# A change to a kernel

A Trainium2 kernel in raw Bass. Each change is traced through the code before it is run; then its result is given, and at the end why.

## The inputs

From the reference program:

~~~python
D_MODEL = 1024
BATCH = 1
SEQ = 512
DEPTH = 2
DEC_BATCH = 8
DEC_SEQ = 8
PAST_LEN = 4096
PAGE_SIZE = 128
N_MIXERS = 2
N_LAYERS_A = (DEPTH + 1) // 2
N_LAYERS_B = DEPTH // 2
PLE_DIM = 256
CONV_W = 4
D_RNN = 1536
N_BLOCKS_A = 6
BLOCK_A = D_RNN // N_BLOCKS_A
LRU_C = 8.0
INNER_M = 2 * D_MODEL
N_HEADS_M = 4
HEAD_DIM_M = INNER_M // N_HEADS_M
QKV_BLOCK = 4
N_QKV_BLOCKS = INNER_M // QKV_BLOCK
CHUNK_M = 64
D_FF = ((8 * D_MODEL + 3 * 256 - 1) // (3 * 256)) * 256
EPS = 1e-6
kernel_name = "hybrid_rglru_mlstm_decoder_step"
~~~

The reference program's inputs, by name, type and shape:

~~~text
x_prompt: float32 [1, 512, 1024]
x_sample: float32 [8, 8, 1024]
state_rglru_conv: float32 [1, 8, 3, 1536]
state_rglru_h: float32 [1, 8, 1536]
state_mlstm_conv: float32 [1, 8, 3, 2048]
state_mlstm_C: float32 [1, 8, 4, 512, 512]
state_mlstm_n: float32 [1, 8, 4, 512]
state_mlstm_m: float32 [1, 8, 4]
p_prompt: float32 [2, 1, 512, 256]
p_sample: float32 [2, 8, 8, 256]
norm_mix: float32 [2, 1024]
norm_ffn: float32 [2, 1024]
norm_final: float32 [1024]
rg_w_in: float32 [1, 1024, 3072]
rg_conv_w: float32 [1, 4, 1536]
rg_conv_b: float32 [1, 1536]
rg_w_r: float32 [1, 6, 256, 256]
rg_b_r: float32 [1, 1536]
rg_w_i: float32 [1, 6, 256, 256]
rg_b_i: float32 [1, 1536]
rg_lambda: float32 [1, 1536]
rg_w_out: float32 [1, 1536, 1024]
ml_w_in: float32 [1, 1024, 4096]
ml_conv_w: float32 [1, 4, 2048]
ml_conv_b: float32 [1, 2048]
ml_w_q: float32 [1, 512, 4, 4]
ml_w_k: float32 [1, 512, 4, 4]
ml_w_v: float32 [1, 512, 4, 4]
ml_w_gates: float32 [1, 6144, 8]
ml_b_gates: float32 [1, 8]
ml_norm: float32 [1, 2048]
ml_w_out: float32 [1, 2048, 1024]
ffn_w_up: float32 [2, 1024, 5632]
ffn_w_down: float32 [2, 2816, 1024]
ple_w_proj: float32 [2, 256, 1024]
ple_w_gate: float32 [2, 1024, 1024]
ple_b_gate: float32 [2, 1024]
~~~

## The kernel

This version passes the check below. Parts that the changes do not touch are left out, as marked.

~~~python
import itertools
from contextlib import ExitStack, contextmanager
import concourse.bass as bass
from concourse import mybir
F32 = mybir.dt.float32
F32R = mybir.dt.float32r
ALU = mybir.AluOpType
ACT = mybir.ActivationFunctionType
ds = bass.ds
P = 128
D_MODEL, SEQ, DEC_B, DEC_S = 1024, 512, 8, 8
N_STOK = DEC_B * DEC_S
# ... lines 13 to 27 left out
WSCAN = SEQ + DEC_B * HSEG
NEG = -1.0e30
TOTAL = 484
RING = 4
FIRST = 1
UNITS = 8
CSLOTS = 6
HALVES = 2 * UNITS * HEADS
FORMS = {"11": (0, 0, 0), "12": (0, 1, 0), "22": (0, 1, 1), "s3": (0, 0, 1), "s1": (1, 0, 0), "s2": (1, 1, 0), "s4": (1, 2, 0)}
PRODUCTS = [("11", "x11"), ("12", "x21"), ("s2", "t2"), ("s3", "t3"), ("s1", "t1"), ("s4", "x22"), ("22", "t4")]
T_FORMS = ("t1", "t2", "t3", "t4")
UP_JOBS = [(g, j) for g, (_, gn) in enumerate(GROUPS) for j in range(gn // 2)]
FFN_SLABS = sum(8 * (gn // 2) + 4 * (gn // 2) for _, gn in GROUPS)
FFN_FIRST = (84, 84 + FFN_SLABS + 20 + 96)
GROUP_FIRST = [sum(12 * (gn // 2) for _, gn in GROUPS[:g]) for g in range(len(GROUPS))]
def seven(g, j):
    return g > 0 or j > 1
SEVEN_JOBS = [gj for gj in UP_JOBS if seven(*gj)]
def seven_first(layer, g, j):
    return FFN_FIRST[layer] + GROUP_FIRST[g] + 8 * j
SUM_SLABS = {seven_first(layer, g, j) + k + 1 for layer in range(2) for g, j in SEVEN_JOBS for k in range(4)}
LAYER_SUM_SLABS = 4 * len(SEVEN_JOBS)
SEVEN_STARTS = [(2, 0, 1, 3, 6, 4, 5, 7), (7, 0, 1, 6, 5, 2, 3, 4), (0, 4, 5, 6, 7, 1, 2, 3)]
FIRST_ORDER = [(0, 1, 2, 3, 4, 5, 6), (0, 1, 2, 3, 4, 5, 6), (0, 3, 4, 5, 1, 2, 6)]
DOWN_BANKS = [((0, 1, 6, 7), (2, 3, 4, 5)), ((0, 1, 6, 7), (2, 3, 4, 5))]
def seven_number(layer, g, j):
    return layer * len(SEVEN_JOBS) + SEVEN_JOBS.index((g, j))
def seven_banks(g, j):
    a, b, c, d, e, f, k, x = SEVEN_STARTS[g]
    for _ in range(j - (2 if g == 0 else 0)):
        a, b, c, d, e, f, k, x = d, f, k, e, x, b, c, a
    return (a, b, c, d, e, f, k), (tuple(sorted((x, a))), (b, c))
HI_SLOTS, LO_SLOTS, RAW_SLOTS = (0, 1), (2, 3), (4, 5)
STATES_STORED = [16 * (1 + len(range(slot, HALVES, CSLOTS))) for slot in range(CSLOTS)]
UNIT_BANKS = (4, 5, 6, 7)
VECS_LOADED = 16 * 7
ROWS_LOADED = 16 * 8
STATE_JOBS = 2
RG_N = 6
RG_SLABS = 10 * RG_N
DVE_SLABS = 4 * (RG_N - 1)
OUT_SLABS = (11, 1, 6, 6)
OUT_AHEAD = (5, 1, 6, 6)
def rg_slabs(s):
    return 0 if s == 0 else 10 * s - 2
def xb_use(s):
    return 2 * s if s else 1
def g_use(s):
    return 2 * s + 1
def r_use(b):
    return 2 * b + 2
# ... lines 79 to 86 stand in the diff
        return [("v0", (4,)), ("v1", (5,)), ("v2", (6,)), ("v3", (7,)), ("v4", (0,)), ("qt", UNIT_BANKS), ("gates", (2, 3)),
                ("qs", (1,)), ("gate_rows", (2, 3)), ("kt", UNIT_BANKS), ("ks", (0,)), ("vs", (4, 5)), ("sc0", (2,)), ("st", (6, 7)), ("sc13", (3,)),
                ("cols", (0,)), ("sel0", (1,)), ("sel2", (0,)), ("sc2s", (1,)), ("u0", UNIT_BANKS),
                ("r0", (2,)), ("r1", (3,)), ("r2", (1,)), ("r3", (2,)), ("pv0", (3,)), ("u1", UNIT_BANKS), ("pv1", (1,))] \
            + [(name, {"ds": (2,), "pv2": (3,), "pv3": (1,), "den": (3,), "cp0": (1,), "hp": (3,), "cp1": (2,), "cp2": (2,), "cn": (1,),
# ... lines 92 to 98 stand in the diff
DONE = {(h, name): i + 1 for i, (h, name, _) in enumerate(PIECES)}
DIAG_USED = [max(DONE[h, name] for name in ("v4", "qt", "qs", "kt", "ks", "vs")) for h in range(HEADS)]
def at(h, name):
    return BANKS[h, name][0]
FREED = {(h, name, b): sum(b in banks for _, _, banks in PIECES[:i + 1])
         for i, (h, name, own) in enumerate(PIECES) for b in own}
PROBS_AT = [0, 512, 896, 1152, 1280]
TOKEN_TILES = [(i * P, min(P, T - i * P)) for i in range(-(-T // P))]
class Tally:
    looped = None
    def __init__(self, step=1):
        self.step, self.at, self.k, self.j, self.per = step, 0, 0, None, 0
    def adv(self, n=1):
        if self.j is None:
            assert Tally.looped is None, "a tally that the loop doesn't know"
            self.at += n
        else:
            self.k += n
        return self.now()
    def now(self):
        if self.j is None or not self.per:
            return (self.at + self.k) * self.step
        return self.j * (self.per * self.step) + (self.at + self.k) * self.step
def is_zero(count):
    return isinstance(count, int) and count == 0
@contextmanager
def loop(eng, n, per):
    with eng.Fori(0, n) as j:
        Tally.looped = per
        for t, p in per.items():
            t.j, t.per, t.k = j, p, 0
        yield j
        for t, p in per.items():
            assert t.k == p, (t.k, p)
            t.j, t.k, t.at = None, 0, t.at + p * n
        Tally.looped = None
def hybrid_trunk(nc, I, O):
    ctx = ExitStack()
    with ctx:
        def sb_in(stack, name, shape, dt=F32):
            return stack.enter_context(nc.sbuf_tensor(name, shape, dt))
        def sb(name, shape, dt=F32):
            return sb_in(ctx, name, shape, dt)
        credits = {}
        def sem(name, credit=0):
            s = ctx.enter_context(nc.semaphore(name))
            credits[id(s)] = credit
            return s
        waits_passed = {}
        def give_credit(eng, *sems):
            for s in sems:
# ... lines 150 to 227 left out
        with ExitStack() as p0:
# ... lines 229 to 232 left out
            XC_HI, XC_LO = sb_in(p0, "XC_HI", [P, 2, T], F32R), sb_in(p0, "XC_LO", [P, 2, T], F32R)
# ... lines 234 to 314 left out
        ps = ctx.enter_context(nc.psum_tensor("ps", [P, 8, 512], F32))
# ... lines 316 to 327 left out
        act_step, dve_step, pool_step = sem("act_step"), sem("dve_step"), sem("pool_step")
# ... lines 329 to 356 left out
        piece_done = sem("piece_done")
# ... lines 358 to 400 left out
        def _(sp):
# ... lines 402 to 496 left out
            def ple(layer):
                for m in range(4):
                    slab(w_slab(I["ple_w_proj"][layer], 0, slice(m * 256, m * 256 + 256)))
                with loop(sp, 2, {lo_t: 8}) as j:
                    for m in range(2):
                        for k in range(4):
                            slab(w_slab(I["ple_w_gate"][layer], k, ds(j * 512 + m * 256, 256)))
# ... lines 504 to 518 left out
            with loop(sp, 4, {lo_t: 8}) as j:
                for m in range(2):
                    for k in range(4):
                        slab(w_slab(ml_in, k, ds(j * 512 + m * 256, 256)))
# ... lines 523 to 544 left out
            def spread_rows(h):
                for name in ("den", "ds"):
                    bank = at(h - 1, name)
                    sp.wait_ge(bank_freed[bank], FREED[h - 1, name, bank])
                sp.wait_ge(piece_done, DONE[h - 1, "ds"])
# ... lines 550 to 579 left out
            for g in range(2):
# ... lines 581 to 583 left out
                with loop(sp, 2, {lo_t: 8}) as j:
                    for m in range(2):
                        for k in range(4):
                            slab(w_slab(ml_out, 4 * g + k, ds(j * 512 + m * 256, 256)))
# ... lines 588 to 617 left out
        def _(pool):
# ... lines 619 to 662 left out
            def rg_pads(c0):
                pool.tensor_copy(
                    XB_PAD[:, :, XB0:XB0 + DEC_B * SEG].rearrange("p m (b t) -> p m b t", b=DEC_B)[:, :, :, 0:TAIL],
                    RG_STATE_IN[:, ds(c0, 2), 0:24].rearrange("p m (b t) -> p m b t", b=DEC_B)).then_inc(pads_ready, 1)
# ... lines 667 to 717 left out
            def g_lo(j, dst_h, dst_l, src):
                pool.tensor_tensor(dst_l[:, ds(j * 2, 2), :], src[:, :, :], dst_h[:, ds(j * 2, 2), :].bitcast(F32),
# ... lines 720 to 837 left out
            def values_lo(h):
                pool.wait_ge(v_high, h + 1)
                if not h:
                    pool.wait_ge(piece_done, DONE[h, "pv3"])
# ... lines 842 to 863 left out
            def small_lo(j, dst_h, dst_l):
                pool.wait_ge(y_hi, ys.adv())
                pool.tensor_tensor(dst_l[:, ds(j, 2), :], GATED[:, :, :], dst_h[:, ds(j, 2), :].bitcast(F32),
# ... lines 867 to 887 left out
        def _(act):
# ... lines 889 to 917 left out
            def prep(c0, gain, hi, norm=True):
                act.wait_ge(x_ready, xr.adv())
                stand_alone(act)
                for m in range(2):
                    if gain is None:
                        ins = act.activation(hi[:, ds(c0 + m, 1), :], X[:, ds(c0 + m, 1), :], ACT.Copy)
                    else:
                        ins = act.activation(hi[:, ds(c0 + m, 1), :], X[:, ds(c0 + m, 1), :], ACT.Copy,
                                             scale=VECS1[:, ds(gain + c0 + m, 1)])
                ins.then_inc(xn_hi, 1)
                if norm:
# ... lines 929 to 932 left out
                    act.activation(SQUARES[:, :, :], X[:, ds(c0, 2), :], ACT.Square).then_inc(sq_ready, 1)
# ... lines 934 to 1143 left out
            def gate(s, c, bias):
                return act.activation(GATE[:, c].rearrange("p (h n) -> p h n", h=2), psv[:, s, c, :, 0:HALF_T], ACT.Sigmoid,
                                      bias=VECS2[:, ds(bias, 1)])
# ... lines 1147 to 1299 left out
            def sample_values(h, g):
                act.wait_ge(piece_done, DONE[h, f"n{g}"])
                act.activation(NUM_ROWS[:, g, :], ps[:, 0, :], ACT.Copy).then_inc(bank_freed[0], 1)
            def squares(h):
                act.wait_ge(bank_freed[at(h, "pv3")], FREED[h, "pv3", at(h, "pv3")])
# ... lines 1305 to 1315 left out
            def square_denominators(h):
                for name in ("den", "ds"):
# ... lines 1318 to 1320 left out
            def prompt_normaliser(h):
                bank = at(h, "cn")
                act.wait_ge(piece_done, DONE[h, "cn"])
# ... lines 1324 to 1350 left out
            bank = at(0, "ks")
            act.wait_ge(bank_freed[bank], FREED[0, "ks", bank])
            for g in range(2):
                t0 = SEQ + g * GROUP_T
                for c in range(4):
                    ins = act.activation(
                        K_TOKENS[:, g, c, :].rearrange("p (j r t) -> p j r t", j=4, r=4),
                        K_T[:, c, t0:t0 + GROUP_T].rearrange("p (j t) -> p j t", j=4).unsqueeze(2).broadcast_to([P, 4, 4, DEC_S]), ACT.Copy)
            ins.then_inc(k_stack_in, 1)
            values_hi(0)
            act.activation(ONES_R[:, :], ONES[:, :], ACT.Copy).then_inc(ones_ready, 1)
            act.wait_ge(t1_ready, 1)
            act.activation(EXP_ROW[:, :], M_ROW[:, :], ACT.Exp, scale=-1.0)
            act.activation(OLD_W_ROW[:, :], OLD_W_ROW[:, :], ACT.Exp)
            link(act.activation(KEY_W_ROW[:, :], KEY_W_ROW[:, :], ACT.Exp))
            for g in range(2):
                ins = act.activation(
                    KEY_W_STACK[:, g, :].rearrange("p (j r t) -> p j r t", j=4, r=4)[:, :, 0:3, :],
                    KEY_W_ROW[:, SEQ + g * GROUP_T:SEQ + g * GROUP_T + GROUP_T].rearrange("p (j t) -> p j t", j=4)
                    .unsqueeze(2).broadcast_to([HEADS, 4, 3, DEC_S]), ACT.Copy)
            ins.then_inc(rows_ready, 1)
            key_stack(0)
            for h in range(HEADS):
                if h == 0:
                    bank = at(0, "sel2")
                    act.wait_ge(piece_done, DONE[0, "sel2"])
                    act.activation(SAMPLE_ROWS[:, :, :], ps[:, bank, 0:3 * N_STOK].rearrange("p (k t) -> p k t", k=3), ACT.Copy)\
                        .then_inc(bank_freed[bank], 1)
                    value_stack(0)
                    exps_(0)
                else:
                    for c in range(4):
                        query(h, c)
                    value(h, 0)
                    value(h, 1)
                    value_stack(h)
                    value(h, 2)
                    key_stack(h)
                    value(h, 3)
                    value(h, 4)
                    values_hi(h)
                    root_mean(h - 1, "hn", SEQ, N_STOK)
                    if h == HEADS - 1:
                        gains(0)
                        gains(1)
                    probs_hi(h)
                weighted_keys(h)
                if h == HEADS - 1:
                    gains(2)
                if h == 0:
                    act.wait_ge(rows_stored, 48)
# ... lines 1402 to 1408 stand in the diff
                square_denominators(h)
                prompt_state(h, 0)
                prompt_state(h, 1)
                root_mean(h, "hp", 0, SEQ)
                prompt_normaliser(h)
                if h + 1 < HEADS:
                    sample_columns(h + 1, "qs", Q_T)
                    sample_columns(h + 1, "ks", K_T)
                prompt_state(h, 2)
                sample_values(h, 1)
                if h == HEADS - 1:
                    for slot in HI_SLOTS:
                        act.wait_ge(c_stored[slot], STATES_STORED[slot])
                    for k in range(4):
                        split_hi()
                sample_end(h)
            for g in range(2):
                if g:
                    misc.adv(STATE_JOBS)
                    uses[0].adv()
                    uses[1].adv()
                with loop(act, 2, {**split_per(8), jobs: 8, uses[0]: 1, uses[1]: 1, blk: 2}) as j:
                    for m in range(2):
                        for k in range(4):
                            split_hi()
                        jobs.adv(4)
                        b = blk.adv()
                        act.wait_ge(psum_freed[m], uses[m].adv())
                        stand_alone(act)
                        act.activation(GATE[:, :, :], GATE[:, :, :], ACT.Sigmoid).then_inc(silu_done, 1)
                        act.wait_ge(y_ready, b)
                        stand_alone(act)
                        act.activation(B_HI[:, ds(4 * j + 2 * m, 2), :], GATED[:, :, :], ACT.Copy).then_inc(y_hi, 1)
                if g:
                    act.wait_ge(acc_clear, 4)
                else:
                    root_mean(HEADS - 1, "hn", SEQ, N_STOK)
                with loop(act, 2, {**split_per(8), jobs: 8, uses[0]: 1, uses[1]: 1,
                                   **({xr: 2, sq_t: 2} if g else {})}) as j:
                    for m in range(2):
                        for k in range(4):
                            split_hi()
                        jobs.adv(4)
                        uses[m].adv()
                        if g:
                            prep(4 * j + 2 * m, G_FFN + 8, A_HI)
            ffn(1, G_FFN + 8, A_HI, G_HI)
            last_ple(P_PROJ)
        @block.vector
        def _(dve):
# ... lines 1459 to 1464 left out
            def xn_lo(c0, gain, hi, lo):
                dve.wait_ge(xn_hi, hi_t.adv())
                if gain is None:
                    dve.tensor_tensor(lo[:, ds(c0, 2), :], X[:, ds(c0, 2), :], hi[:, ds(c0, 2), :].bitcast(F32),
                                      ALU.subtract).then_inc(xn_ready, 1)
                    return
                for m in range(2):
                    ins = dve.scalar_tensor_tensor(
                        lo[:, ds(c0 + m, 1), :], X[:, ds(c0 + m, 1), :], VECS1[:, ds(gain + c0 + m, 1)],
                        hi[:, ds(c0 + m, 1), :].bitcast(F32), ALU.mult, ALU.subtract)
# ... lines 1475 to 1486 left out
            def conv(src, dst, c0, V, cw, cb, per):
                for k in range(CONV_W):
                    for m in range(2):
                        o = dst[:, m, 0:WCONV]
                        wk = V[:, ds(cw + k * per + c0 + m, 1)]
                        if k == 0:
                            ins = dve.tensor_scalar(o, src[:, m, 0:WCONV], wk, V[:, ds(cb + c0 + m, 1)], ALU.mult, ALU.add)
# ... lines 1494 to 1567 left out
            def rg_xc_lo(s):
                dve.wait_ge(xc_hi, s + 1 + FIRST)
                xp, xs = xc_seg(s)
                hp, hs = tight(XC_HI)
                lp, ls = tight(XC_LO)
                dve.tensor_tensor(lp, xp, hp.bitcast(F32), ALU.subtract)
# ... lines 1574 to 1675 left out
            def add_to_x(n_slabs, s, c0, ready):
                dve.wait_ge(slab_used, jobs.adv(n_slabs) + 2 * RING)
                xx = pair4(X[:, ds(c0, 2), :])
# ... lines 1679 to 1743 left out
            def ahead(layer, g, j, part):
                if part == 0:
# ... lines 1746 to 1817 left out
            def ple(P_PROJ, gain, hi, lo):
# ... lines 1819 to 1822 left out
                with loop(dve, 2, {jobs: 8, uses[0]: 1, uses[1]: 1, hi_t: 2, step: 2, sq_sum: 2}) as j:
                    for m in range(2):
# ... lines 1825 to 1828 left out
                        link(dve.tensor_tensor(GATE[:, :, :], GATE[:, :, :], P_PROJ[:, ds(c0, 2), :], ALU.mult))
                        dve.tensor_tensor(X[:, ds(c0, 2), :], X[:, ds(c0, 2), :], GATE[:, :, :], ALU.add).then_inc(x_ready, 1)
# ... lines 1831 to 2011 left out
            def update(h, u):
                g, kc = divmod(u, 4)
                dve.wait_ge(piece_done, DONE[h, f"u{u}"])
                for j in range(4):
                    b, slot = 4 * g + j, (2 * UNITS * h + 2 * u + j // 2) % CSLOTS
                    c = C_HALVES[:, slot, j % 2, :]
                    dve.scalar_tensor_tensor(c, c, old_w(h)[:, DEC_S * b + DEC_S - 1:DEC_S * b + DEC_S], ps[:, 4 + j, :], ALU.mult, ALU.add)\
                        .then_inc(bank_freed[4 + j], 1)
# ... lines 2020 to 2031 left out
            def sample_denominators(h):
                bank = at(h, "ds")
                dve.wait_ge(piece_done, DONE[h, "ds"])
                link(dve.scalar_tensor_tensor(DEN[:, SEQ:T], ps[:, bank, 0:N_STOK], -1.0, rows_of[h % 2][:, 1, :], ALU.mult, ALU.max))
                dve.tensor_tensor(DEN[:, SEQ:T], ps[:, bank, 0:N_STOK], DEN[:, SEQ:T], ALU.max)
                nt = N_SAMPLES[:, :, h, :].rearrange("p b k -> p k b")
                link(dve.tensor_tensor(nt, nt, old_w(h)[:, DEC_S - 1:N_STOK:DEC_S].unsqueeze(1).broadcast_to([P, 4, DEC_B]), ALU.mult))
                dve.tensor_tensor(nt, nt, ps[:, bank, N_STOK:N_STOK + 32].rearrange("p (k b) -> p k b", k=4), ALU.add).then_inc(bank_freed[bank], 1)
                dve.wait_ge(bank_freed[bank], FREED[h, "ds", bank])
            def prompt_denominators(h):
                bank = at(h, "den")
                if h == 0:
                    dve.wait_ge(rows_spread, 16)
                dve.wait_ge(piece_done, DONE[h, "den"])
                link(dve.scalar_tensor_tensor(DEN[:, 0:SEQ], ps[:, bank, :], -1.0, EXP_NEG_M[:, 0:SEQ], ALU.mult, ALU.max))
                dve.tensor_tensor(DEN[:, 0:SEQ], ps[:, bank, :], DEN[:, 0:SEQ], ALU.max).then_inc(bank_freed[bank], 1)
                dve.wait_ge(bank_freed[bank], FREED[h, "den", bank])
            bank = at(0, "cols")
            dve.wait_ge(piece_done, DONE[0, "cols"])
            dve.tensor_copy(KEY_COLS[:, 0:4, :], ps[:, bank, 0:32].rearrange("p (i g) -> p i g", g=8))
            dve.tensor_copy(KEY_WEIGHTS[:, :, :], ps[:, bank, 40:48].rearrange("p (g h) -> p g h", g=2))
            dve.tensor_copy(KEY_COLS[0:N_STOK, 4, :], ps[0:N_STOK, bank, 32:40]).then_inc(bank_freed[bank], 1)
            dve.wait_ge(bank_freed[bank], FREED[0, "cols", bank])
            dve.wait_ge(lo_rows, 1)
            dve.tensor_scalar(V_NEG[:, :, :], KEY_WEIGHTS[:, :, :], LO_ROWS[:, 1:2], None, ALU.mult).then_inc(v_neg, 1)
            for h in range(HEADS):
                if h == 0:
                    decay_exponents(0)
                    k_stack_lo(0)
                    v_stack_lo(0)
                    old_queries(0)
                    first_scores(0)
                    more_scores(0)
                    update(0, 0)
                    old_sums(0)
                    update(0, 1)
                else:
                    add_squares(h - 1, N_Q[:, :, :], squares_s, sums_s)
                    for c in range(4):
                        key(h, c)
                    old_queries(h)
                    v_stack_lo(h)
                    square_mean(h - 1, "hn", 0, SEQ, N_STOK)
                    k_stack_lo(h)
                    first_scores(h)
                    update(h, 0)
                    more_scores(h)
                    update(h, 1)
                    old_sums(h)
                    normalise(h - 1, SEQ, N_STOK, 2 * h)
                update(h, 2)
# ... lines 2083 to 2090 stand in the diff
                if h == HEADS - 1:
                    xn_lo(0, G_MIX + 8, A_HI, A_LO)
                    xn_lo(2, G_MIX + 8, A_HI, A_LO)
                update(h, 6)
                update(h, 7)
                if h + 1 < HEADS:
                    decay_exponents(h + 1)
                else:
                    dve.wait_ge(piece_done, DONE[h, "cp3"])
                    xn_lo(4, G_MIX + 8, A_HI, A_LO)
                    xn_lo(6, G_MIX + 8, A_HI, A_LO)
                normalise(h, 0, SEQ, 2 * h + 1)
            add_squares(HEADS - 1, N_Q[:, :, :], squares_s, sums_s)
            def states():
                for s, srcs in ((0, ((RG_ROWS[:, :].rearrange("p (b n) -> p b n", b=3), ps[0:36, 0:3, :]),
                                     (N_ROWS[:, 0, :], ps[:, 3, 0:P]), (N_ROWS[0:16, 1, :], ps[0:16, 3, P:2 * P]))),
                                (1, ((ML_ROWS[:, :].rearrange("p (b n) -> p b n", b=4), ps[0:27, 4:8, :]),))):
                    dve.wait_ge(misc_done, misc.adv() + FIRST)
                    uses[s].adv()
                    for dst, src in srcs:
                        for half in range(2):
                            dve.wait_ge(cp_stored[half], 32 * HEADS)
                        dve.tensor_copy(dst, src).then_inc(states_out, 1)
                    so[0] += len(srcs)
                    dve.wait_ge(states_out, so[0])
                    dve.nop().then_inc(psum_freed[s], 1)
            for g in range(2):
                if g:
                    states()
                with loop(dve, 2, {jobs: 8, uses[0]: 1, uses[1]: 1, blk: 2, ys: 2}) as j:
                    for m in range(2):
                        b = blk.adv()
                        y = ys.adv()
                        dve.wait_ge(slab_used, jobs.adv(4) + 2 * RING)
                        dve.wait_ge(y_ready, b - 1)
                        dve.tensor_tensor(pair5(GATE[:, :, :]), psv[:, m, :, :, 0:HALF_T], RB, ALU.mult).then_inc(psum_freed[m], 1)
                        uses[m].adv()
                        dve.wait_ge(silu_done, y)
                        dve.wait_ge(y_lo, b - 1 + FIRST)
                        dve.tensor_tensor(GATED[:, :, :], GATE[:, :, :], XC[:, ds(8 * g + 4 * j + 2 * m, 2), :], ALU.mult)\
                            .then_inc(y_ready, 1)
                if not g:
                    square_mean(HEADS - 1, "hn", HALF_T, SEQ, N_STOK)
                    normalise(HEADS - 1, SEQ, N_STOK, 2 * HEADS)
                if g:
                    dve.wait_ge(acc_clear, 4)
                with loop(dve, 2, {jobs: 8, uses[0]: 1, uses[1]: 1, **({hi_t: 2, sq_sum: 2} if g else {})}) as j:
                    for m in range(2):
                        add_to_x(4, m, 4 * j + 2 * m, bool(g))
                        if g:
                            xn_lo(4 * j + 2 * m, G_FFN + 8, A_HI, A_LO)
# ... lines 2142 to 2145 left out
        def _(pe):
# ... lines 2147 to 2153 left out
            def job(s, pairs, operand, before=None, first=0, last=None, own=False, hi_first=False):
                if first == 0:
                    use(s)
                for i in range(first, pairs if last is None else last):
# ... lines 2158 to 2160 left out
                    if hi_first and i == 0:
                        n = slabs.adv()
                        pe.wait_ge(hi_ready, n + DVE_SLABS + LAYER_SUM_SLABS)
                        for part in range(2):
                            if part:
                                pe.wait_ge(lo_ready, n + RING)
                            for k, m, h in itertools.product(range(2), range(2), range(2)):
# ... lines 2168 to 2170 left out
                                if part:
# ... lines 2172 to 2226 left out
            def between(i):
                pe.wait_ge(xn_ready, i + 1)
                if i == 2:
                    pe.wait_ge(rows_loaded, ROWS_LOADED)
                    use(1)
                    pe.transpose(ps[:, 4, P:P + 112], VEC_ROWS[0:112, 1, :], IDENT[0:112, 0:112])
                    pe.transpose(ps[:, 4, 256:384], N_IN_ROWS[:, :], IDENT[:, :])
                    for c in range(CR):
                        pe.transpose(ps[:, 5, c * 32:c * 32 + 32], RG_IN_ROWS[:, c * P:c * P + P], IDENT[0:32, 0:32])
                    for c in range(CI):
                        ins = pe.transpose(ps[:, 6, c * 24:c * 24 + 24], ML_IN_ROWS[:, c * P:c * P + P], IDENT[0:24, 0:24])
                    ins.then_inc(misc_done, 1)
                if i == 3:
                    use(1)
                    pe.wait_ge(diag_ready, 1)
                    for t0, n in TOKEN_TILES:
                        dst = ps[:, 4, t0:t0 + n] if t0 < SEQ else ps[:, 5, 0:n]
                        ins = pe.matmul(dst, ONES[0:n, :], DIAG[0:n, t0:t0 + n], start=True, stop=True)
                    ins.then_inc(misc_done, 1)
            job(0, 4, chunks(A_HI, A_LO), between)
# ... lines 2247 to 2383 left out
            def last_ple(P_HI, P_LO, hi, lo, xn0):
# ... lines 2385 to 2387 left out
                def between(i):
                    if i == 1:
                        use(1)
                        pe.wait_ge(xf_ready, 2)
                        for t in range(4):
                            for c in range(4):
                                ins = turn_out(t, c, 4 + t, c * P)
                        ins.then_inc(turned, 1)
                    if i == 2:
                        pe.wait_ge(xf_ready, 3)
                        pe.wait_ge(tile_sums, 1)
                        for c in range(4):
                            turn_out(4, c, 4, c * P)
                        for t in range(5):
                            if t % 2 == 0:
                                pe.wait_ge(tile_sums, 2 + t // 2)
                            for c in range(2):
                                ins = turn_out(t, 4 + c, 5 + t // 2, t % 2 * 2 * P + c * P)
                        ins.then_inc(turned, 1)
                job(0, 4, chunks(hi, lo), between)
# ... lines 2408 to 2454 left out
            def projection(h, name):
# ... lines 2456 to 2458 left out
                for c in range(4):
                    for j in range(4):
                        rows = slice(32 * j, 32 * j + 32)
                        ins = pe.matmul(ps[32 * c:32 * c + 32, UNIT_BANKS[j], :], QKV_DIAG[rows, "qk".index(name), c, rows], XC[rows, 4 * h + c, 0:SEQ],
# ... lines 2463 to 2511 left out
                take(h, "sc13")
                scores(h, 1, at(h, "sc13"), 0)
                done(h, "sc13", scores(h, 3, at(h, "sc13"), 384))
            def scores_2s(h):
                take(h, "sc2s")
                bank = at(h, "sc2s")
                scores(h, 2, bank, 0)
                for name in ("qs", "ks"):
                    pe.wait_ge(bank_freed[at(h, name)], FREED[h, name, at(h, name)])
                for c in range(4):
                    ins = pe.matmul(ps[0:N_STOK, bank, 2 * P:2 * P + N_STOK], K_T[:, c, SEQ:T], Q_T[:, c, SEQ:T], start=c == 0, stop=c == 3)
                done(h, "sc2s", ins)
            def unit(h, u):
                g, kc = divmod(u, 4)
                n = 2 * UNITS * h + 2 * u
                if u == 0:
                    pe.wait_ge(q_old_ready, h + 1)
                if kc == 0:
                    take(h, f"n{g}")
                for half in range(2):
                    pe.wait_ge(c_loaded[(n + half) % CSLOTS], 16 * ((n + half) // CSLOTS + 1))
                for j in range(4):
                    ins = pe.matmul(ps[32 * j:32 * j + 32, 0, :], Q_OLD[:, kc, 4 * g + j, :], C_HALVES[:, (n + j // 2) % CSLOTS, j % 2, :],
                                    start=kc == 0, stop=kc == 3)
                if kc == 3:
                    done(h, f"n{g}", ins)
                if u == 0:
                    for name in ("st", "vs"):
                        for bank in BANKS[h, name]:
                            pe.wait_ge(bank_freed[bank], FREED[h, name, bank])
                take(h, f"u{u}")
                for j in range(4):
                    ins = pe.matmul(ps[:, 4 + j, :], KW_STACK[32 * j:32 * j + 32, g, kc * P:kc * P + P], V_STACK[32 * j:32 * j + 32, g, :],
                                    start=True, stop=True)
                done(h, f"u{u}", ins)
            def weighted(h, v, between=None):
                bank = at(h, f"pv{v}")
                if v == 0:
                    for name in ("sc0", "sc13", "sc2s"):
                        pe.wait_ge(bank_freed[at(h, name)], FREED[h, name, at(h, name)])
                take(h, f"pv{v}")
                if h:
                    if v == 0:
                        pe.wait_ge(probs_high, 4 * h)
                        pe.wait_ge(v_low, 4 * h + 4)
                    cols = slice(v * P, v * P + P)
                    for part in range(3):
                        if v == 0 and part == 2:
                            pe.wait_ge(probs_low, 4 * h)
                        for i in range(4):
                            own = slice(PROBS_AT[i], PROBS_AT[i + 1])
                            a, b = ((v_hi(h, i)[:, cols], P_HI_OF[h][:, own]), (V_LO[:, i, cols], P_HI_OF[h][:, own]),
                                    (v_hi(h, i)[:, cols], PROBS_LO[:, own]))[part]
                            ins = pe.matmul(ps[:, bank, i * P:SEQ], a, b, start=i == 0 and part == 0, stop=i == 3 and part == 2)
                        if between:
                            between(part)
                    done(h, f"pv{v}", ins)
                    return
                for i in range(4):
                    ins = pe.matmul(ps[:, bank, i * P:SEQ], V_ROWS[:, i, v * P:v * P + P], PROBS[:, PROBS_AT[i]:PROBS_AT[i + 1]],
                                    start=i == 0, stop=i == 3)
                    if between and i < 3:
                        between(i)
                done(h, f"pv{v}", ins)
            def denominators(h):
                bank = at(h, "den")
                take(h, "den")
                if h:
                    pe.wait_ge(ones_ready, 1)
                    for part, t in enumerate((P_HI_OF[h], PROBS_LO)):
                        for i in range(4):
                            ins = pe.matmul(ps[:, bank, i * P:SEQ], ONES_R[:, :], t[:, PROBS_AT[i]:PROBS_AT[i + 1]],
                                            start=i == 0 and part == 0, stop=i == 3 and part == 1)
                    done(h, "den", ins)
                    return
                for i in range(4):
                    ins = pe.matmul(ps[:, bank, i * P:SEQ], ONES[:, :], PROBS[:, PROBS_AT[i]:PROBS_AT[i + 1]], start=i == 0, stop=i == 3)
                done(h, "den", ins)
            def sample_sums(h, part):
                bank = at(h, "ds")
                if part == 0:
                    take(h, "ds")
                    pe.wait_ge(nq_ready, h + 1)
                    pe.matmul(ps[:, bank, 0:N_STOK], ONES[0:N_STOK, :], own_probs[h % 2], start=True, stop=False)
                    for c in range(4):
                        pe.matmul(ps[:, bank, 0:N_STOK], ONES[:, :], N_Q[:, c, :], start=False, stop=c == 3)
                else:
                    for kb in range(2 * part - 2, 2 * part):
                        for g in range(2):
                            c0 = N_STOK + 8 * kb + 4 * g
                            ins = pe.matmul(ps[:, bank, c0:c0 + 4], KW_STACK[:, g, kb * P:kb * P + P].bitcast(F32), KEY_SEL[:, g, :],
                                            start=True, stop=True)
                    if part == 2:
                        done(h, "ds", ins)
            def state_passes(h, kc, i, bank, parts):
                keys = slice(kc * P, kc * P + P)
                for part in parts:
                    k, v = ((K_HI[:, i, keys], v_hi(h, i)), (K_LO[:, i, keys], v_hi(h, i)),
                            (K_HI[:, i, keys], V_LO[:, i, :]))[part]
                    if part == 2 and kc == 0:
                        pe.wait_ge(v_low, 4 * h + i + 1)
                    ins = pe.matmul(ps[:, bank, :], k, v, start=i == 0 and part == 0, stop=i == 3 and part == 2)
                return ins
            def prompt_state(h, kc, between=None):
                bank = at(h, f"cp{kc}")
                if h or kc:
                    take(h, f"cp{kc}")
                if h and kc == 0:
                    states_of_high_values(h)
                for i in range(4):
                    ins = state_passes(h, kc, i, bank, (0, 1, 2) if kc else (2,))
                    if between and i < 3:
                        between(i)
                done(h, f"cp{kc}", ins)
            def states_of_high_values(h):
                bank = at(h, "cp0")
                pe.wait_ge(v_high, h + 1)
                pe.wait_ge(k_high, 4 * h + 4)
                for part in range(2):
                    if part:
                        pe.wait_ge(k_low, h + 1)
                    for i in range(4):
                        state_passes(h, 0, i, bank, (part,))
            def prompt_sums(h):
                bank = at(h, "cn")
                take(h, "cn")
# ... lines 2638 to 2640 left out
                done(h, "cn", ins)
# ... lines 2642 to 2663 left out
            def prompt_squares(h):
                square_sum(h, "hp", 0, SEQ, Q_T[:, 0, 0:SEQ], sums_p)
# ... lines 2666 to 2671 left out
            gates(XM, CI, (12,), xm_copied)
            gates(XC, 0, (0, 4, 8), xc_silu)
            projection(0, "q")
            done(0, "gates", gates(XC, 0, (12,), xc_silu))
            sample_projection(0, "q")
            take(0, "gate_rows")
            pe.wait_ge(gate_sel, 1)
            for hf in range(2):
                ins = pe.matmul(ps[0:36, 2 + hf, 0:HALF_T], GATE_SEL[:, :], SUMS[:, hf * HALF_T:hf * HALF_T + HALF_T], start=True, stop=True)
            done(0, "gate_rows", ins)
            projection(0, "k")
            sample_projection(0, "k")
            value_stack(0)
            first_scores(0)
            sample_key_rows(0)
            scores_13(0)
            take(0, "cols")
            pe.wait_ge(rows_ready, 1)
            for i, (t0, n) in enumerate(TOKEN_TILES):
                for k, t in enumerate((A_ROW, KEY_W_ROW)):
                    pe.transpose(ps[0:n, 0, i * 8 + 4 * k:i * 8 + 4 * k + 4], t[:, t0:t0 + n], IDENT[0:4, 0:4])
            for g in range(2):
                ins = pe.transpose(ps[:, 0, 40 + 4 * g:44 + 4 * g], KEY_W_STACK[:, g, :], IDENT[0:4, 0:4])
            done(0, "cols", ins)
            broadcast("sel0", MAX_ROW)
            sample_broadcasts()
            scores_2s(0)
            for h in range(HEADS):
                if h == 0:
                    unit(0, 0)
                    for i in range(4):
                        key_rows(0, i)
                    weighted(0, 0)
                    unit(0, 1)
                    weighted(0, 1)
                else:
                    projection(h, "q")
                    value(h, 0)
                    value(h, 1)
                    value_stack(h)
                    projection(h, "k")
                    value(h, 2)
                    square_sum(h - 1, "hn", 0, N_STOK, N_Q[:, 0, :], sums_s)
                    sample_key_rows(h)
                    value(h, 3)
                    value(h, 4)
                    first_scores(h)
                    unit(h, 0)
                    scores_13(h)
                    scores_2s(h)
                    unit(h, 1)
# ... lines 2723 to 2736 stand in the diff
                    take(h, "cp0")
                    states_of_high_values(h)
                    unit(h, 5)
                    prompt_state(h, 0)
                prompt_state(h, 1)
                prompt_squares(h)
                unit(h, 6)
                def small_products(i):
                    if i == 0:
                        prompt_sums(h)
                    elif h + 1 < HEADS:
                        sample_projection(h + 1, "qk"[i - 1])
                prompt_state(h, 2, small_products)
                unit(h, 7)
                state_and_numerators(h)
            def states():
                use(0)
                pe.wait_ge(bank_freed[at(HEADS - 1, "ds")], FREED[HEADS - 1, "ds", at(HEADS - 1, "ds")])
                pe.wait_ge(bank_freed[at(HEADS - 1, "cn")], FREED[HEADS - 1, "cn", at(HEADS - 1, "cn")])
                for c in range(CR):
                    pe.transpose(ps[0:36, c // 4, (c % 4) * P:(c % 4) * P + P], RG_STATE_OUT[:, c, :], IDENT[:, :])
                pe.transpose(ps[:, 3, 0:P], N_SAMPLES[:, :, :, :].rearrange("p b h k -> p (b h k)"), IDENT[:, :])
                pe.transpose(ps[0:16, 3, P:2 * P], N_PROMPT[:, :, :].rearrange("p h k -> p (h k)"), IDENT[:, :]).then_inc(misc_done, 1)
                use(1)
                for c in range(CI):
                    ins = pe.transpose(ps[0:27, 4 + c // 4, (c % 4) * P:(c % 4) * P + P], ML_CONV_OUT[:, c, :], IDENT[:, :])
                ins.then_inc(misc_done, 1)
            y0 = y_done[0]
            for g in range(2):
                if g:
                    states()
                if g == 0:
                    for b in range(4):
                        pe.wait_ge(bank_freed[b], max(n for (_, _, at), n in FREED.items() if at == b))
                    job(0, 4, chunks(A_HI, A_LO), lambda i: pe.wait_ge(xn_ready, 16 + i + 1), hi_first=True)
                    square_sum(HEADS - 1, "hn", HALF_T, N_STOK, N_Q[:, 0, :], sums_s)
                    pe.wait_ge(bank_freed[7], FREED[HEADS - 1, "u7", 7])
                    job(1, 4, chunks(A_HI, A_LO))
                    for s in range(2):
                        job(s, 4, chunks(A_HI, A_LO))
                else:
                    with loop(pe, 2, {slabs: 8, uses[0]: 1, uses[1]: 1}) as j:
                        for s in range(2):
                            job(s, 4, chunks(A_HI, A_LO))
                with loop(pe, 2, {slabs: 8, uses[0]: 1, uses[1]: 1}) as j:
                    for s in range(2):
                        job(s, 4, chunks(B_HI, B_LO), lambda i: pe.wait_ge(y_lo, y0 + 4 * g + i + 1 + FIRST))
            y_done[0] += 8
            ffn(1, A_HI, A_LO, G_HI, G_LO, 12, 20)
            last_ple(P_HI, P_LO, A_HI, A_LO, 24)
_OUTS = [("y_prompt", (1, 512, 1024)), ("y_sample", (8, 8, 1024)),
# ... lines 2788 to 2807 left out
~~~

## The check

Each version is built for the chip and then run in the instruction-level simulator with its race detector on. The run must end, and the outputs must be finite and agree with the reference within bounds. A version can fail by a data race, a semaphore race, a deadlock, NaN or inf, wrong values, a read of memory that it has not written, or a refusal by the build. The simulator fills memory that was never written with NaN and refuses most reads of bytes that still belong to an earlier tile.

## Change 1, to the kernel above

~~~diff
--- before.py
+++ after.py
@@ -79,8 +79,10 @@
 def i_use(b):
     return 2 * b + 3 if b < RG_N - 1 else 2 * RG_N
 def head_order(h):
-    tail = [("u2", UNIT_BANKS), ("ds", (1,)), ("pv2", (2,)), ("n0", (0,)), ("u3", UNIT_BANKS), ("pv3", (3,)), ("den", (2,)),
-            ("u4", UNIT_BANKS)] + [("cp0", (3,)), ("u5", UNIT_BANKS)][::1 if h else -1] + [("cp1", (1,)), ("hp", (2,)), ("u6", UNIT_BANKS), ("cn", (3,))] \
+    middle = [("u2", UNIT_BANKS), ("ds", (1,)), ("pv2", (2,)), ("n0", (0,)), ("u3", UNIT_BANKS), ("pv3", (3,)), ("den", (2,))]
+    if h:
+        middle = [("u2", UNIT_BANKS), ("pv1", (3,)), ("n0", (0,)), ("u3", UNIT_BANKS), ("ds", (1,)), ("pv2", (2,)), ("pv3", (3,))]
+    tail = middle + ([("u4", UNIT_BANKS), ("den", (2,))] if h else [("u4", UNIT_BANKS)]) + [("cp0", (3,)), ("u5", UNIT_BANKS)][::1 if h else -1] + [("cp1", (1,)), ("hp", (2,)), ("u6", UNIT_BANKS), ("cn", (3,))] \
         + [("next qs", (2,)), ("next ks", (3,))] * (h + 1 < HEADS) \
         + [("cp2", (1,)), ("n1", (0,)), ("u7", UNIT_BANKS), ("cp3", (1,)), ("nt", (2,))]
     if h == 0:
@@ -92,7 +94,7 @@
                        "next qs": (3,), "next ks": (1,)}.get(name, banks)) for name, banks in tail]
     return [("qt", UNIT_BANKS), ("v0", (3,)), ("v1", (2,)), ("vs", (0, 1)), ("kt", UNIT_BANKS), ("v2", (2,)),
             ("hn", (3,)), ("st", (4, 5)), ("v3", (2,)), ("v4", (6,)), ("sc0", (1,)), ("u0", UNIT_BANKS), ("sc13", (2,)), ("sc2s", (3,)),
-            ("u1", UNIT_BANKS), ("r0", (1,)), ("r1", (2,)), ("r2", (3,)), ("r3", (1,)), ("pv0", (2,)), ("pv1", (3,))] + tail
+            ("u1", UNIT_BANKS), ("r0", (1,)), ("r1", (2,)), ("r2", (3,)), ("r3", (1,)), ("pv0", (2,))] + tail
 PIECES = [(h + {"hn": -1, "next qs": 1, "next ks": 1}.get(name, 0), name.split()[-1], banks)
           for h in range(HEADS) for name, banks in head_order(h)] + [(HEADS - 1, "hn", (4,))]
 BANKS = {(h, name): banks for h, name, banks in PIECES}
@@ -1402,7 +1404,10 @@
                 for v in range(4):
                     prompt_values(h, v)
                     key_hi(h, v)
-                sample_values(h, 0)
+                    if h and v == 1:
+                        sample_values(h, 0)
+                if not h:
+                    sample_values(h, 0)
                 squares(h)
                 if h == HEADS - 1:
                     gains(3)
@@ -2083,8 +2088,11 @@
                 key_sums(h)
                 update(h, 3)
                 sample_denominators(h)
+                if h:
+                    update(h, 4)
                 prompt_denominators(h)
-                update(h, 4)
+                if not h:
+                    update(h, 4)
                 add_squares(h, Q_T[:, :, 0:SEQ], squares_p, sums_p)
                 update(h, 5)
                 square_mean(h, "hp", 0, 0, SEQ)
@@ -2723,14 +2731,19 @@
                     for i in range(4):
                         key_rows(h, i)
                     weighted(h, 0)
+                unit(h, 2)
+                if h:
                     weighted(h, 1)
-                unit(h, 2)
+                    unit(h, 3)
                 weighted(h, 2, lambda i: sample_sums(h, i))
-                unit(h, 3)
+                if not h:
+                    unit(h, 3)
                 weighted(h, 3)
-                denominators(h)
+                if not h:
+                    denominators(h)
                 unit(h, 4)
                 if h:
+                    denominators(h)
                     prompt_state(h, 0)
                     unit(h, 5)
                 else:
~~~

### Trace

1. Hunks in order.
 - `head_order`: `middle` is unchanged for h = 0. For h ≥ 1 the piece list becomes u2, pv1(3), n0(0), u3, ds(1), pv2(2), pv3(3), and u4 now precedes den(2). It feeds `PIECES`, `DONE` and `FREED`.
 - The h ≥ 1 head list loses `("pv1", (3,))`, which moves into the tail.
 - ACT: for h ≥ 1, `sample_values(h, 0)` moves inside the v loop, after v == 1. It touches bank 0, `NUM_ROWS[:, 0]` and `bank_freed[0]`.
 - DVE: for h ≥ 1, `update(h, 4)` moves before `prompt_denominators(h)`. It touches banks 4–7 and 2, and `C_HALVES`.
 - PE: for h ≥ 1 the order becomes unit 2, weighted 1, unit 3, weighted 2 with sample sums, weighted 3, unit 4, denominators.

2. Does the PE issue pieces in the order that `DONE` numbers them? For h = 1, `unit(h, 2)` ends with `done(h, "u2", ins)`, and weighted 1 gives pv1. `unit(h, 3)` has kc = 3, so `done(h, f"n{g}", ins)` gives n0, then u3 follows. `weighted(h, 2, lambda i: sample_sums(h, i))` calls `between(part)` after each of three parts. Part 2 ends in `done(h, "ds", ins)`, before `done(h, f"pv{v}", ins)`, so the order is ds, pv2. Then come pv3, u4, den, cp0, u5. The list reads u2, pv1, n0, u3, ds, pv2, pv3, u4, den, cp0, u5. The two agree piece by piece, and heads 2 and 3 use the same list.

3. Is head 0 untouched? Its PE branch already calls `weighted(0, 1)`. It then runs unit 2, weighted 2, unit 3, weighted 3, denominators, unit 4. `middle` for h = 0 is u2, ds, pv2, n0, u3, pv3, den, then u4, cp0/u5 reversed. On DVE, `if not h: update(h, 4)` stays after the denominators, and ACT runs `sample_values` after the loop. Head 0 keeps its old order on every engine.

4. Do the bank counts change for h ≥ 1? Bank 1 before: r0, r3, ds, cp1, cp2, cp3; after: the same. Bank 2: r1, pv0, pv2, den, hp, next qs, nt; the same. Bank 3: r2, pv1, pv3, cp0, cn, next ks; the same. Bank 0: vs, n0, n1; the same. Banks 4–7: u1, u2, u3, u4, u5; the same. Every `FREED` value is therefore what it was, and the owner before each `take` is unchanged. Only the interleaving across banks moves. The body of `take` is left out, but its per-bank counts are equal.

5. Can ACT block on the earlier `sample_values(h, 0)`? It waits `DONE[h, "n0"]`, now between pv1 and u3. ACT has already drained pv0 and pv1. Unit 3's first matmuls need `c_loaded`, while `take(h, "u3")` needs u2 evacuated by `update(h, 2)`; that update comes before `key_sums` on DVE. Nothing in n0 needs pv2 or pv3, so n0 arrives while ACT waits. The PE then reaches weighted 2 on bank 2, which only needs pv0 freed, a step ACT did at v = 0. No cycle forms.

6. Does bank 0 come free in time for n1? `unit(h, 4)` has kc = 0 and runs `take(h, "n1")`. n0 is freed by `.then_inc(bank_freed[0], 1)` in `sample_values`, now before `prompt_values(h, 2)`. That is earlier than before, so the wait is met.

7. `NUM_ROWS[:, 0]` is written earlier in ACT's order. Could the previous head's reader still be using it? The numerators of head h−1 end with its `nt` piece. ACT writes only after `DONE[h, "n0"]`, which counts past `nt` of h−1 on the same PE queue. The Trainium skill states that matmuls start and complete in program order, so that reader has finished. The next reader, head h's numerators, still follows n1.

8. Is DVE's order compatible with the PE's? For h = 1 the PE gives u3, ds, pv2, pv3, u4, den. DVE runs update 3, sample denominators, update 4, prompt denominators. u4's take needs the four bank frees of update 3, done first. ds needs r3 off bank 1, `nq_ready` at h+1 from earlier work, and key products already in SBUF. den needs pv2 off bank 2, an ACT drain. cp0 then needs pv3 off bank 3. Each wait points backwards. Leaving `update(h, 4)` second would have been harmful here, since den now follows u4 on the PE, but `update(h, 4)` needs nothing from den.

9. `key_sums` sits between updates 2 and 3, and its body is left out. A wait there for all four `key_hi` results would need pv3, which comes after u3 on the PE and needs only update 2. u4, which needs update 3, comes after pv3. That arrangement would not close a cycle either.

10. ACT's later waits: `squares(h)` waits for pv3's bank to be freed, by ACT itself. `square_denominators(h)` waits for den and ds. den now needs u4, which needs n1's bank (step 6), update 3 and loaded C halves, and none of these lies behind `square_denominators` on ACT. The last head's `gains(3)` changes nothing.

11. C slots: u4 of head 1 has n = 24, slots 0 and 1, the same slots as u1. Its load follows the store of update 1, and the unit order 0–7 is unchanged. `update` and `unit` use the same slot formula, so no slot is reused early.

12. `spread_rows(h)` on SP waits for den and ds of h−1 to be freed before rewriting rows. den now comes after u4. A cycle would need SP to sit on that wait before issuing u4's load, which update 1 makes possible. The call site is left out, so the printed lines show no such cycle. The rows stay protected: `FREED[h - 1, "den", bank]` still counts the DVE read.

13. `PROBS_LO`, `P_HI_OF[h]` and `EXP_NEG_M` are read by den one unit later. ACT's `square_denominators(h)` waits for den before moving on to head h+1, so the next `probs_hi` cannot overtake it. Rewriting of `EXP_NEG_M` is gated as in step 12. Start and stop flags are unchanged, and no two groups newly share a bank. n0 stays open in bank 0 during pv1, which uses bank 3.

14. The lists and all three engines move together, and the per-bank sequences are identical. The riskiest new access is the earlier ACT read of bank 0 into `NUM_ROWS`, closed by `act.wait_ge(piece_done, DONE[h, f"n{g}"])`. The remaining doubt is the SP call site of `spread_rows`, where a hang could hide. The forecast is a pass.

Verdict before the run: it passes the check (chance of passing: 83 in 100).

### Result

The version failed with a data race.

~~~text
PsumBankConflict: PSUM bank conflict (core 0): DVE READ(ps) and the earlier PE WRITE(ps) both use PSUM bank 1, partitions 0-31, and nothing orders them: the earlier instruction is PE instruction #6968 and engine DVE is only synchronized with PE instructions through #6964.
Prior Instruction I-15878 :  PE Matmult out=[dt.float32@ps_set+604:[[4096, 128], [1, 4]]] in=[dt.float32@RG_STATE_IN_set+196:[[448, 128], [1, 4]], dt.float32@KW_STACK_set+896:[[1024, 128], [1, 128]]] start_tensor_calc=True stop_tensor_calc=True tile_size=(128, 128) tile_position=(0, 0)  update:S[piece_done]++1
Current Instruction I-7491 : DVE TensorScalarPtr wait:S[piece_done]>=73 out=[dt.float32@SQUARE_SUM_set+1088:[[1152, 128], [1, 64]]] in=[dt.float32@ps_set+512:[[4096, 128], [1, 64]], -1, dt.float32@RG_STATE_IN_set+64:[[448, 128], [1, 64]]] op0=AluOpType.mult reverse0=False op1=AluOpType.max reverse1=False apply_transpose=False is_tensor_scalar_addr=False is_scalar_tensor_tensor=True is_tensor_tensor_scan=False negate_second_output=False  update:S[dve_step]++1
~~~

## Trying a fix

DVE's wait for 73 on `piece_done` is `DONE[1, "ds"]`, yet it orders DVE only behind PE #6964. The write in PE #6968 starts at column 92 of bank 1: `c0` for kb = 3, g = 1, the last matmul of `sample_sums(1, 2)`. For h ≥ 1, `weighted` calls `between(2)` after its last product but puts pv2's increment on that earlier `ins`. The four matmuls #6965 to #6968 follow it, so pv2's increment makes 73 and ds's makes 74, despite the order of the `done` calls. Before the change, `update(h, 3)` waited for u3, issued after both; moving `unit(h, 3)` ahead of weighted 2 removed that cover. DVE must wait for both increments, hence for `DONE[h, "pv2"]`. Head 0 has a product after `between(2)` and is right. In `spread_rows`, the wait on the freed ds bank already covers the same count.

~~~diff
--- before.py
+++ after.py
@@ -2037,5 +2037,5 @@
             def sample_denominators(h):
                 bank = at(h, "ds")
-                dve.wait_ge(piece_done, DONE[h, "ds"])
+                dve.wait_ge(piece_done, DONE[h, "pv2" if h else "ds"])
                 link(dve.scalar_tensor_tensor(DEN[:, SEQ:T], ps[:, bank, 0:N_STOK], -1.0, rows_of[h % 2][:, 1, :], ALU.mult, ALU.max))
                 dve.tensor_tensor(DEN[:, SEQ:T], ps[:, bank, 0:N_STOK], DEN[:, SEQ:T], ALU.max)
~~~

For head 1 the wait becomes 74, which only the increment on #6968 completes, so the whole of bank 1's ds group is ordered before DVE's reads. Nothing that the PE needs to finish weighted 2 lies behind this DVE wait: bank 2 is drained by ACT. No count changes, and head 0 keeps its wait. The remaining risk is a second fault from the moved pieces, chiefly in left-out loads, stores or `take`. Chance of passing: 88 in 100.

The patched version passed the check.

The pass confirms that waiting for `DONE[h, "pv2"]` orders DVE's reads behind ds; the patched version was not run on a chip. The patch cures the fault: 74 is exactly the count that ds's increment completes, so no excess order is added and the change stays whole. Another repair would issue the last ds matmuls before pv2's last product in `weighted`, as head 0 does; ds's increment would then make 73, as `DONE` numbers it.

## Why change 1 failed

The deciding rule is that increments count in the order of the instructions that carry them, not of the `done` calls. It comes from the code and the message. The body of `done` is left out; that it puts the increment on the `ins` passed to it is read from its calls, and the message bears it out by showing `update:S[piece_done]++1` on #6968.

On a chip (not run) the hazard is real: the Trainium skill's PSUM page says TensorE writing and VectorE reading one bank and quadrant raises an error and mostly returns wrong data. Whether they overlap depends on timing.

The trace in hindsight. Step 2 failed: "Part 2 ends in `done(h, "ds", ins)`, before `done(h, f"pv{v}", ins)`, so the order is ds, pv2." It took the order of the Python calls for the order of the increments, without asking which matmul each `ins` names.

Step 8 saw that ds now follows u3, but did not notice that `update(h, 3)` had been the wait covering ds. Its remark that leaving `update(h, 4)` second "would have been harmful" is unsupported: den needs u4 issued, and u4's take needs update 3, not update 4.

Step 4's per-bank lists omit vs and sc0 from bank 1, v1, v2, v3 and sc13 from bank 2, v0, hn and sc2s from bank 3, and qt, kt, st, v4, u0, u6 and u7 from banks 4–7. Its conclusion of equal counts stands. Step 14's doubt about `spread_rows` was not the fault, and neither was the ACT read of bank 0 that it called the riskiest new access. The patched version passed with both as the change left them.

To carry over. Where pieces share one counting semaphore and one piece is emitted from a callback inside another, check which instruction each increment is attached to, not the order of the `done` calls. When a change issues a later piece earlier, check what the wait for that piece had been covering.
